# A change to a kernel

A Trainium2 kernel in Tile. Each change is traced through the code before it is run; then its result is given, and at the end why.

## The inputs

From the reference program:

~~~python
D_MODEL = 1024
BATCH = 1
SEQ = 512
DEPTH = 2
CHUNK = 64
LEFT_CHUNKS = 8
BAND = (LEFT_CHUNKS + 1) * CHUNK
HEAD_DIM = 64
N_HEADS_A = 8
N_HEADS_C = 8
WIDTH_A = N_HEADS_A * HEAD_DIM
WIDTH_C = N_HEADS_C * HEAD_DIM
POOL_WINDOWS = (2, 4, 8, 16)
N_POOL_GROUPS = 4
POOL_GROUP_DIM = 128
WIDTH_B = N_POOL_GROUPS * POOL_GROUP_DIM
REL_CLIP = 128
N_REL = 2 * REL_CLIP + 1
N_BRANCHES = 3
D_FF = 2816
Q_BLOCK = 128
N_MOD = 9
EPS = 1e-6
NEG_INF = -1e30
SPLIT_SIZES = (WIDTH_A, WIDTH_A, WIDTH_A, WIDTH_B, WIDTH_C, WIDTH_C, WIDTH_C, N_HEADS_C, N_BRANCHES * D_MODEL)
D_IN = sum(SPLIT_SIZES)
SPLIT_POINTS = tuple(int(p) for p in np.cumsum(SPLIT_SIZES)[:-1])
kernel_name = "hybrid_chunk_causal_encoder"
_drawn_inputs = setup_inputs
def setup_inputs(seed: int = 0) -> dict:
    key = jax.random.key(seed)
    ks = jax.random.split(key, 18)
    nrm = lambda k, shape, s: jax.random.normal(k, shape, jnp.float32) * s
    return {
        "x": nrm(ks[0], (BATCH, SEQ, D_MODEL), 1.0),
        "c": nrm(ks[1], (BATCH, D_MODEL), 1.0),
        "w_ada": nrm(ks[2], (DEPTH, D_MODEL, N_MOD * D_MODEL), 0.5 * D_MODEL ** -0.5),
        "b_ada": nrm(ks[3], (DEPTH, N_MOD * D_MODEL), 0.02),
        "norm_gain": 1.0 + nrm(ks[4], (DEPTH, 3, D_MODEL), 0.05),
        "ffn_w_gate": nrm(ks[5], (DEPTH, 2, D_MODEL, D_FF), D_MODEL ** -0.5),
        "ffn_w_up": nrm(ks[6], (DEPTH, 2, D_MODEL, D_FF), D_MODEL ** -0.5),
        "ffn_w_down": nrm(ks[7], (DEPTH, 2, D_FF, D_MODEL), D_FF ** -0.5),
        "w_in": nrm(ks[8], (DEPTH, D_MODEL, D_IN), D_MODEL ** -0.5),
        "qk_gain": 1.0 + nrm(ks[9], (DEPTH, 4, HEAD_DIM), 0.05),
        "rel_bias": nrm(ks[10], (DEPTH, N_HEADS_A, N_REL), 0.5),
        "forget_bias": 1.0 + 3.0 * jax.random.uniform(ks[11], (DEPTH, N_HEADS_C), jnp.float32),
        "w_pool": nrm(ks[12], (DEPTH, N_POOL_GROUPS, POOL_GROUP_DIM, POOL_GROUP_DIM), POOL_GROUP_DIM ** -0.5),
        "pool_scale": 1.0 + nrm(ks[13], (DEPTH, WIDTH_B), 0.05),
        "w_branch": nrm(ks[14], (DEPTH, N_BRANCHES, WIDTH_A, D_MODEL), WIDTH_A ** -0.5),
        "w_out": nrm(ks[15], (DEPTH, D_MODEL, D_MODEL), D_MODEL ** -0.5),
    }
def setup_inputs(seed=0):
    import zlib
    import numpy as np
    out = dict(_drawn_inputs(seed))
    spreads = {}
    factors = {'norm_gain': 2.765, 'qk_gain': 8.0, 'rel_bias': 4.331, 'pool_scale': 5.154}
    for name, (base, spread) in spreads.items():
        noise = np.random.default_rng([zlib.crc32(name.encode()), seed]).standard_normal(out[name].shape)
        drawn = base * np.exp(spread * noise) if base else spread * noise
        out[name] = __import__('jax').numpy.asarray(drawn.astype(out[name].dtype))
    for name, factor in factors.items():
        out[name] = (out[name] * factor).astype(out[name].dtype)
    return out
~~~

## The kernel

This version passes the check below. Parts that the changes do not touch are left out, as marked.

~~~python
import contextlib
import numpy as np
import concourse.bass as bass
import concourse.tile as tile
from concourse import mybir
from concourse.masks import make_identity
F32 = mybir.dt.float32
F32R = mybir.dt.float32r
I32 = mybir.dt.int32
AF = mybir.ActivationFunctionType
ALU = mybir.AluOpType
AX = mybir.AxisListType
P = 128
T = 512
D = 1024
KD = D // P
FF = 2816
KF = FF // P
L = 2
H = 8
HD = 64
NT = T // P
EPS = 1e-6
NEG = -1e30
BIG = 3.0e38
WINDOWS = (2, 4, 8, 16)
FVOFF = (0, 128, 384, 768)
FVLEN = 1280
def encoder_kernel(tc, xT, c, w_ada, b_ada, gains, w_gate, w_up, w_down, w_qkv, w_f, w_ubg,
# ... lines 30 to 32 left out
    def open_pool(**kw):
        p = tc.tile_pool(**kw)
        pools.append(p)
        return p.__enter__()
    cp = open_pool(name="consts", bufs=1)
    sb = open_pool(name="sb", bufs=1)
# ... lines 39 to 42 left out
    NB, NRAW = 17, 2
    def nm(s):
        uid[0] += 1
        return f"{s}_{uid[0]}"
    def st(shape, dt, tag, bufs):
        return sb.tile(shape, dt, tag=tag, bufs=bufs, name=nm(tag))
    WIDE, ENTRY, NARROW = 0, 8, 16
    def duo(shape, tag="w", place=WIDE):
        if tag == "ptb":
            st([P, 8], F32, "pad", 1)
            t, place = st([P, 4 * T], F32R, tag, 2), 0
            st([P, 16], F32, "pad2", 1)
        else:
            t = st([P, 4 * T + 64], F32R, tag, 3)
        n = int(np.prod(shape))
        parts = []
        for base in (0, 2 * T):
            v = t[:, base + place:base + place + n]
            if len(shape) == 2:
                v = v.rearrange("p (a b) -> p a b", a=shape[0])
            elif len(shape) == 3:
                v = v.rearrange("p (a b c) -> p a b c", a=shape[0], b=shape[1])
            parts.append(v)
        return parts
    def acc(shape=(P, T)):
        return ps.tile(list(shape), F32, tag="acc", bufs=4, name=nm("acc"))
    def mmt(shape=(P, T)):
        return ps.tile(list(shape), F32, tag="mm", bufs=4, name=nm("mm"))
    def blk(tag, dt=F32R):
        bufs = {"xv": 4, "v2": 4, "b": NB}[tag]
        return st([P, 2, T], dt, tag, bufs)
    def t1(cols=T):
        return st([P, cols], F32, "t1", 2)
    def t2(cols=T):
        return st([P, cols], F32, "t2", 3)
# ... lines 78 to 80 left out
    class Task:
        def __init__(self, due, fn, group=None):
            self.due, self.fn, self.group = due, fn, group
        def run(self):
            fn, self.fn = self.fn, None
            if fn is not None:
                fn()
    def later(delay, fn, group=None):
        t = Task(pe[0] + delay, fn, group)
        tasks.append(t)
        return t
    def poll(everything=False, group=None):
        if polling[0]:
            return
        polling[0] = True
        while True:
            ready = [t for t in tasks if t.fn is None or everything or t.due <= pe[0]
                     or (group is not None and t.group == group)]
            if not ready:
                break
            t = min(ready, key=lambda z: z.due)
            tasks.remove(t)
            t.run()
        polling[0] = False
    def triple(o, lh, ll, rh, rl, start, stop):
        poll()
        mm(o, lh, rh, start=start, stop=False)
        mm(o, lh, rl, start=False, stop=False)
        mm(o, ll, rh, start=False, stop=stop)
        pe[0] += 3.0 * max(o.shape[-1], 256) / T
    def add_product(o, lefts, rights, start):
        for k, ((lh, ll), (rh, rl)) in enumerate(zip(lefts, rights)):
            poll()
            mm(o, lh, rh, start=start and k == 0, stop=False, skip_group_check=True)
            mm(o, lh, rl, start=False, stop=False, skip_group_check=True)
            mm(o, ll, rh, start=False, stop=k == 3, skip_group_check=True)
            pe[0] += 3.0 * HALF / T
    ident = cp.tile([P, P], F32, name="ident")
    make_identity(nc, ident)
    ones = cp.tile([P, P], F32, name="ones")
    nc.vector.memset(ones, 1.0)
    silc = [st([P, D], F32, "b", NB)]
    sil_dram = dr.tile([1, D], F32, name="sil_dram")
# ... lines 124 to 142 left out
    badac = cp.tile([P, L, 9, KD], F32, name="badac")
    nc.sync.dma_start(badac, b_ada)
    gainc = cp.tile([P, L, 3, KD], F32, name="gainc")
    nc.sync.dma_start(gainc, gains)
    qkgc = cp.tile([P, L, 4], F32, name="qkgc")
    psc = cp.tile([P, L, 4], F32, name="psc")
    fbc = cp.tile([H, L], F32, name="fbc")
    icnt = cp.tile([P, 4, 16], F32, name="icnt")
    qg8 = cp.tile([P, L, 4], F32, name="qg8")
    def late_inputs():
        for tile_, src in ((qkgc, qk_gain), (psc, pool_scale), (fbc, fbias), (icnt, inv_cnt)):
            nc.sync.dma_start(tile_, src)
        nc.sync.dma_start(sil_dram, crow)
        nc.vector.tensor_scalar(qg8, qkgc, HD ** -0.5, None, op0=ALU.mult)
    hhi = cp.tile([P, KD, T], F32R, name="hhi")
    hlo = cp.tile([P, KD, T], F32R, name="hlo")
    x_dram = dr.tile([4, P, 2 * T], F32, name="x_dram")
    fv_dram = [dr.tile([H, FVLEN], F32, name=f"fv_dram{l}") for l in range(L)]
    last = {}
    @contextlib.contextmanager
    def after(what):
        if what in last:
            with tc.issue_after(last[what]):
                yield
        else:
            yield
    modc, apre = badac, gainc
    def mod_step(l, j, d, tag="raw"):
        raw = st([P, D], F32, tag, {"v2": 4, "raw": NRAW, "b": NB}[tag])
        with after("dma"):
            nc.sync.dma_start(raw, w_ada[l, j, d])
        dot = lambda: mod_dot(raw, l, j, d)
        return dot() if in_start[0] else dot
    def mod_dot(raw, l, j, d):
        m = modc[:, l, j, d:d + 1]
        with after("norm"):
# ... lines 179 to 194 left out
    mod_tag = ["v2"]
    loaded = []
    def mod_pop(behind=1):
        mod_flush(behind)
        if mod_ptr[0] < len(mod_queue):
            loaded.append(mod_step(*mod_queue[mod_ptr[0]], mod_tag[0]))
            mod_ptr[0] += 1
    def mod_due(l, j, count):
        return min(len(mod_queue), (l * 9 + j) * 8 + count - 16)
    def mod_flush(behind=0):
        while len(loaded) > behind:
            loaded.pop(0)()
    def mod_need(l, j, count=KD):
        due = mod_due(l, j, count)
        while mod_ptr[0] < due:
            mod_pop(2)
        while mod_ptr[0] - len(loaded) < due:
            loaded.pop(0)()
    MOD_RATE = [1.0]
    in_ffn = [True]
# ... lines 215 to 217 left out
    def behind(engine):
        if engine in gate:
            with tc.issue_after(gate[engine]):
                yield
        else:
            yield
    def side_work(side=True):
        mod_flush()
        if quiet[0] > 0:
            quiet[0] -= 1
            if quiet[0] == 0:
                gate.clear()
        elif side and in_ffn[0] and mod_tag[0] != "raw":
            mod_credit[0] += MOD_RATE[0]
            while mod_credit[0] >= 1.0:
                mod_credit[0] -= 1.0
                mod_pop()
    def wchunk(src, shape, side=True, spare=None, lo_eng=None, place=WIDE):
        lo_eng = lo_eng or nc.vector
        side_work(side)
        raw = st([P] + list(shape), F32, *(("b", NB) if spare else ("raw", NRAW)))
# ... lines 239 to 255 left out
        for _ in range(3):
# ... lines 257 to 265 left out
    def rsqrt(v, n):
        return list(rsqrt_steps(v, n))[-1]
    def xd(d):
        return x_blocks[d // 2][:, d % 2, :]
    HALF = T // 2
    class Norm:
        def __init__(self, l, s, xtag):
            self.l, self.s, self.xtag = l, s, xtag
            self.ssum = st([P, T], F32, "ssum", 1)
            self.xa = [None] * 4
            self.work = [None, None]
            self.state = [0, 0]
            self.pieces = [[], []]
        def sq(self, d, hs):
# ... lines 280 to 295 left out
            nc.scalar.activation(self.xa[d // 2][:, d % 2, cols], x, AF.Identity, scale=apre[:, self.l, self.s, d:d + 1])
        def front(self, hs, bank):
            if self.state[hs] > 0:
                return
            self.state[hs] = 1
            w = self.work[hs]
            pv = bank((P, 2))
            for t in range(2):
                mm(pv[:, t:t + 1], w[:, t * P:(t + 1) * P], ones[:, 0:1], start=True, stop=True)
            v = st([P, 2], F32, "nt_v", 2)
            nc.vector.tensor_scalar(v, pv, 1.0 / D, EPS, op0=ALU.mult, op1=ALU.add)
            r = rsqrt(v, 2)
            for t in range(2):
                nc.vector.tensor_scalar(w[:, HALF + t * P:HALF + (t + 1) * P], ident, r[:, t:t + 1], None, op0=ALU.mult)
        def back(self, hs, bank):
            self.back_start(hs, bank)
            while self.pieces[hs]:
                self.pieces[hs].pop(0)()
        def back_start(self, hs, bank):
# ... lines 315 to 322 left out
            def piece(d):
                b = modc[:, self.l, 3 * self.s, d:d + 1]
                t = self.xa[d // 2][:, d % 2, cols]
                nc.vector.tensor_tensor(t, rb, t, op=ALU.mult)
                hi = hhi[:, d, cols]
                a_ins = nc.scalar.activation(hi, t, AF.Identity, bias=b)
                v_ins = nc.vector.scalar_tensor_tensor(hlo[:, d, cols], t, b, hi.bitcast(F32),
                                                       op0=ALU.add, op1=ALU.subtract)
                gate["scalar"], gate["vector"] = a_ins.ins, v_ins.ins
                last["norm"] = v_ins.ins
            self.pieces[hs] = [lambda d=d: piece(d) for d in range(KD)]
            for d in range(KD):
                later(STEP * d, lambda d=d: self.pieces[hs].pop(0)() if len(self.pieces[hs]) == KD - d else None)
    def split_to(hi, lo, src):
        nc.scalar.copy(hi, src)
        nc.vector.tensor_tensor(lo, src, hi.bitcast(F32), op=ALU.subtract)
    def k_outer(chunk_src, nch, lhs_rhs, before_last=None):
        if before_last is None:
            parts, nheld = [(None, slice(0, T), [acc() for _ in range(4)])], 2
        else:
            parts = [(hs, slice(hs * HALF, (hs + 1) * HALF), [b((P, HALF)) for _ in range(4)])
                     for hs, b in enumerate((mmt, acc))]
            nheld = 3
        def go(part, j, chunks):
            _, cols, accs = part
            for c, hi, lo in chunks:
                for kk in range(2):
                    a, b, x, y = lhs_rhs(hi[:, kk, :], lo[:, kk, :], 2 * c + kk, j)
                    triple(accs[j], a, b, x[:, cols], y[:, cols], start=(c == 0 and kk == 0),
                           stop=(c == nch - 1 and kk == 1))
        held = []
# ... lines 354 to 368 left out
        for part in parts:
            for j in range(4):
                go(part, j, held[:-2])
            for j in range(4):
                go(part, j, held[-2:])
                yield j, part[0], part[2][j]
    def residual_tail(d, hs, acc_j, gate, nxt):
        cols = slice(0, T) if hs is None else slice(hs * HALF, (hs + 1) * HALF)
        x = xd(d)[:, cols]
        nc.vector.scalar_tensor_tensor(x, acc_j, gate, x, op0=ALU.mult, op1=ALU.add)
        if nxt is not None:
            nxt.norm.sq(d, hs)
            if d == KD - 1 and hs == 0:
                later(FRONT, lambda: nxt.norm.front(0, mmt))
                later(BACK, lambda: nxt.norm.back_start(0, mmt))
    FRONT, BACK, FRONT1, BACK1 = 8, 24, 16, 28
    FRONT2, BACK2 = 16, 28
    STEP = 3
    T_FIRST, T_STEP = 40, 16
    T_FIRST1, T_STEP1 = 8, 7
    FIRST, SECOND = slice(0, HALF), slice(HALF, T)
    def minus(o, a, b):
        nc.vector.tensor_tensor(o, a, b, op=ALU.subtract)
    class Blocks:
        def __init__(self, xa=None, bias=None):
            self.xa, self.bias = xa, bias
            self.full, self.parts = [None] * 4, [None] * 4
            steps = ((self.h, 0), (self.h, 2), (self.t1_t3, 0), (self.split, 0), (self.t2_t4, 0), (self.split, 2))
            self.todo = [lambda fn=fn, i=i + m: fn(i) for m in range(2) for fn, i in steps]
        def schedule(self, start, step):
            count = len(self.todo)
            for i in range(count):
                later(start + step * i, lambda i=i: self.todo.pop(0)() if len(self.todo) == count - i else None)
        def finish(self):
            while self.todo:
                self.todo.pop(0)()
        def h(self, q):
            if self.xa is None:
                self.full[q] = blk("v2", F32)
                k = slice(2 * q, 2 * q + 2)
                nc.vector.tensor_tensor(self.full[q], hhi[:, k, :].bitcast(F32), hlo[:, k, :].bitcast(F32), op=ALU.add)
            else:
                self.full[q] = self.xa[q]
                for a in range(2):
                    t = self.full[q][:, a, :]
                    nc.scalar.activation(t, t, AF.Identity, bias=self.bias[:, 2 * q + a:2 * q + a + 1])
        def t1_t3(self, m):
            b1, b2 = self.full[m], self.full[m + 2]
            minus(b1[:, :, FIRST], b1[:, :, SECOND], b1[:, :, FIRST])
            minus(b1[:, :, SECOND], b2[:, :, SECOND], b1[:, :, SECOND])
        def t2_t4(self, m):
            b1, b2 = self.full[m], self.full[m + 2]
            minus(b2[:, :, SECOND], b2[:, :, SECOND], b1[:, :, FIRST])
            minus(b2[:, :, FIRST], b2[:, :, FIRST], b2[:, :, SECOND])
        def split(self, q):
            self.parts[q] = blk("b"), blk("b")
            split_to(*self.parts[q], self.full[q])
        def operand(self, name):
            if name[0] == "B":
                k0 = 4 * (int(name[1]) - 1)
                cols = (FIRST, SECOND)[int(name[2]) - 1]
                return [(hhi[:, k0 + k, cols], hlo[:, k0 + k, cols]) for k in range(4)]
            q0, cols = {"T1": (0, FIRST), "T3": (0, SECOND), "T4": (2, FIRST), "T2": (2, SECOND)}[name]
            return [tuple(part[:, k % 2, cols] for part in self.parts[q0 + k // 2]) for k in range(4)]
    class Seven:
        def __init__(self, srcs, place):
            top, low = srcs
            self.place = place
            self.u = st([P, 2, 4, P], F32, "raw", NRAW)
            self.v = st([P, 2, 4, P], F32, "v2", 4)
            for tile_, parts in ((self.u, (low[:, :4], top[:, :4])), (self.v, (low[:, 4:], top[:, 4:]))):
                side_work()
                for i, part in enumerate(parts):
                    last["dma"] = nc.sync.dma_start(tile_[:, i], part).ins
        def put(self, name, pair, src):
            setattr(self, name, pair)
            act_(lambda: nc.scalar.copy(pair[0], src))
            vec_(lambda: nc.vector.tensor_tensor(pair[1], src, pair[0].bitcast(F32), op=ALU.subtract))
        def s1(self):
            vec_(lambda: nc.vector.tensor_tensor(self.u[:, 0], self.u[:, 0], self.v[:, 0], op=ALU.add))
        def a11(self):
            self.put("a", duo((4, P), "w", self.place), self.u[:, 1])
        def s234(self):
            vec_(lambda: nc.vector.tensor_tensor(self.u[:, 1], self.u[:, 0], self.u[:, 1], op=ALU.subtract))
            self.s34 = st([P, 2, 4, P], F32, "pta", 1)
            s2 = self.u[:, 1].unsqueeze(1).to_broadcast([P, 2, 4, P])
            vec_(lambda: nc.vector.tensor_tensor(self.s34, self.v, s2, op=ALU.subtract))
        def pair12(self):
            self.put("p12", duo((2, 4, P), "ptb"), self.u)
        def second(self):
            self.put("b", duo((2, 4, P), "w", self.place), self.v)
        def pair34(self):
            self.put("p34", duo((2, 4, P), "ptb"), self.s34)
        def prepare(self):
            for step in (self.s1, self.a11, self.s234, self.pair12, self.second, self.pair34):
                step()
        def left(self, name):
            if name == "A11":
                return [(self.a[0][:, k], self.a[1][:, k]) for k in range(4)]
            pair, i = {"A22": (self.b, 0), "A12": (self.b, 1), "S1": (self.p12, 0), "S2": (self.p12, 1),
                       "S3": (self.p34, 0), "S4": (self.p34, 1)}[name]
            return [(pair[0][:, i, k], pair[1][:, i, k]) for k in range(4)]
    order = {}
    def in_order(engine, fn):
        if engine in order:
            with tc.issue_after(order[engine]):
                order[engine] = fn().ins
        else:
            order[engine] = fn().ins
    act_ = lambda fn: in_order("act", fn)
    vec_ = lambda fn: in_order("vec", fn)
    def stretch(pairs, blocks, acts):
        srcs = [s for pair in pairs for s in pair]
        order.clear()
        todo = [Seven(srcs[n], ENTRY if n == 0 else NARROW) for n in range(2)]
        todo[0].prepare()
        tens = lambda o, a, b, op: vec_(lambda: nc.vector.tensor_tensor(o, a, b, op=op))
        snap = lambda o, src: act_(lambda: nc.scalar.copy(o, src))
        def use(up, half, part, silu, product):
            cols = slice(half * HALF, (half + 1) * HALF)
            if up:
                tens(product[:, cols], part, silu[:, cols], ALU.mult)
            else:
                act_(lambda: nc.scalar.activation(silu[:, cols], part, AF.Silu))
        def high(pr):
            a = blk("b")
            acts.append(a)
            snap(a[:, 0, :], pr)
            return a, pr
        def low(a, pr):
            tens(a[:, 1, :], pr, a[:, 0, :].bitcast(F32), ALU.subtract)
        before = None
        for n in range(len(srcs)):
            up = n % 2
            now = todo.pop(0)
            nxt = todo[0] if todo else None
            if n + 2 < len(srcs):
                todo.append(Seven(srcs[n + 2], NARROW))
            x, y, w = [(mmt if up else acc)((P, HALF)) for _ in range(3)]
            c = st([P, 3, HALF], F32, "v2", 4)
# ... lines 509 to 552 left out
    def apply(parts, func, **kw):
        o = t1(T)
        n = T // len(parts)
        for i, p in enumerate(parts):
            nc.scalar.activation(o[:, i * n:(i + 1) * n], p, func, **kw)
        return o
    class Ffn:
        def __init__(self, l, s):
            self.l, self.s, self.ms = l, s, 2 * s
            self.norm = self.early = None
        def gate_up(self, which, n, **kw):
            return wchunk((w_gate, w_up)[which][self.l, self.s, n], (KD, P), **kw)
        def prefetch(self, xtag):
            mod_need(self.l, 3 * self.ms + 1)
            self.norm = Norm(self.l, self.ms, xtag)
        def prefetch_weights(self):
            self.pre = [self.gate_up(0, 0, spare="ptb"), self.gate_up(1, 0, spare="ptb"), self.gate_up(0, 1, spare="b")]
        def unit(self, o, w, cols=slice(0, T), ks=range(KD)):
            for k in ks:
                triple(o[:, cols], w[0][:, k, :], w[1][:, k, :], hhi[:, k, cols], hlo[:, k, cols],
                       k == 0, k == KD - 1)
        def act(self, n, pg, pu, sg=None):
            if sg is None:
                sg = apply([pg], AF.Silu)
            pr = t2(T)
            parts = pu if isinstance(pu, list) else [pu]
            m = T // len(parts)
            for i, p in enumerate(parts):
                cols = slice(i * m, (i + 1) * m)
                nc.vector.tensor_tensor(pr[:, cols], p, sg[:, cols], op=ALU.mult)
            a = blk("b")
            split_to(a[:, 0, :], a[:, 1, :], pr)
            return a
        def run(self, nxt):
            l, s, ms = self.l, self.s, self.ms
            in_ffn[0] = True
            mod_tag[0] = "v2"
            parts = ((0, 6), (6, 8), (14, 8))
            for part, (f0, nf) in enumerate(parts):
# ... lines 592 to 638 left out
                for c0 in (0, T):
                    def src(c):
                        r0 = (f0 + 2 * c) * P
                        return w_down[l, s, r0:r0 + 2 * P, c0:c0 + T].rearrange("(k p) c -> p k c", p=P)
                    def ops(hi, lo, kt, j):
                        return (hi[:, j * P:(j + 1) * P], lo[:, j * P:(j + 1) * P],
                                acts[kt][:, 0, :], acts[kt][:, 1, :])
# ... lines 646 to 702 left out
            def product(d, w):
                for n in range(3):
                    for which in range(2):
                        i = 3 * which + n
                        triple(pgs[n][which], w[0][:, i, :], w[1][:, i, :], hhi[:, d, :], hlo[:, d, :],
                               d == 0, d == KD - 1)
# ... lines 709 to 719 left out
    def qkv_chunk(l, col, c, **kw):
        return wchunk(w_qkv[l, 2 * c * P:(2 * c + 2) * P, col * T:(col + 1) * T]
                      .rearrange("(k p) c -> p k c", p=P), (2, T), **kw)
    def proj(l, col, evac, pre=None, norm=None):
        accs = [acc() for _ in range(NT)]
        def three(t, k, hi, lo):
            tk = slice(t * P, (t + 1) * P)
            triple2(accs[t], hhi[:, k, tk], hlo[:, k, tk], hi, lo, k == 0, k == KD - 1)
# ... lines 728 to 753 left out
        held = [(c, *qkv_chunk(l, col, c)) for c in (2, 3)]
# ... lines 755 to 760 left out
    def triple2(o, lh, ll, rh, rl, start, stop):
        triple(o, lh, ll, rh, rl, start, stop)
    def proj_v(l, col, tag, res):
        vt = [None] * NT
        def evac(t, a):
            b = st([P, H, 2, HD], F32R, tag, 4)
            a3 = a.rearrange("p (h d) -> p h d", h=H)
            for odd in range(2):
                hi, lo = b[:, odd::2, odd, :], b[:, odd::2, 1 - odd, :]
                split_to(hi, lo, a3[:, odd::2, :])
            vt[t] = b
        yield from proj(l, col, evac)
        res.extend(vt)
    def proj_qk(l, col, gcol, is_q, res, pre=None, norm=None):
        lows = []
        qs = []
        def evac(t, a):
            if t == 0:
                qs.extend((st([P, NT, T], F32, "ptb", 2), st([P, NT, H], F32, "qss", 1)))
            qn, ss = qs
            nc.scalar.copy(qn[:, t, :], a)
            sq = t2(T)
            nc.scalar.activation(sq, a, AF.Square)
            nc.vector.tensor_reduce(ss[:, t, :], sq.rearrange("p (h d) -> p h d", h=H), axis=AX.X, op=ALU.add)
        yield from proj(l, col, evac, pre, norm)
        qn, ss = qs
        norm_of = {}
        def first():
            v = st([P, NT * H], F32, "nt_v32", 2)
            nc.vector.tensor_scalar(v, ss.rearrange("p t h -> p (t h)"), 1.0 / HD, EPS, op0=ALU.mult, op1=ALU.add)
            norm_of["steps"] = rsqrt_steps(v, NT * H)
            next(norm_of["steps"])
        def step():
            norm_of["r"] = next(norm_of["steps"])
        def scale(t):
            q3 = qn[:, t, :].rearrange("p (h d) -> p h d", h=H)
            r = norm_of["r"][:, t * H:(t + 1) * H].unsqueeze(2).to_broadcast([P, H, HD])
            nc.vector.tensor_tensor(q3, q3, r, op=ALU.mult)
# ... lines 799 to 819 left out
        todo = [first, step, step, step] + [lambda t=t: scale(t) for t in range(NT)]
# ... lines 821 to 824 left out
        def ready(p):
            if len(todo) >= 4 - p:
                if heads[0] < (Q_GATE if is_q else K_GATE)[p]:
                    later(8, lambda: ready(p))
                else:
                    while len(todo) >= 4 - p:
                        todo.pop(0)()
# ... lines 832 to 835 left out
    TURN = 52
    PACE = 5
    Q_GATE, K_GATE = (2, 3, 4, 5), (6, 7, 8, 9)
    def finish_turns(upto=3):
        for todo in turns:
            while len(todo) >= 4 - upto:
                todo.pop(0)()
    def forget(l):
        raw = st([P, KD, H], F32, "yl", 1)
# ... lines 845 to 874 left out
    def causal(dg):
        nc.gpsimd.affine_select(dg, dg, pattern=[[-1, P]], base=0, channel_multiplier=1,
                                compare_op=ALU.is_ge, fill=NEG)
    def strip_a(l, h):
        s = st([P, 768], F32, "strip", 2)
        nc.sync.dma_start(s[:, :T], rel[l, h])
        yield
        nc.gpsimd.memset(s[0:64, T - 64:T], NEG)
        r = [s[:, T - (i + 1) * P:T] for i in range(NT)]
        yield r
        yield r
        yield r
    def strip_c(l, h):
# ... lines 888 to 898 left out
        yield r + [z]
    def attention(qs, ks, vs, strip, ys, filler, budget, group):
        open_pt = {}
        def logits(h, i, strips):
# ... lines 903 to 922 left out
        def turn(h, i, pr):
# ... lines 924 to 937 left out
            if c == 1:
                later(LAG_V, lambda: weigh(h, half, pt), group)
        def weigh(h, half, pt):
            p, off = divmod(h, 2)
            rows = slice(off * HD, off * HD + HD)
# ... lines 943 to 957 left out
            nc.scalar.copy(y[rows, 0, cols], yl[rows, :])
            nc.gpsimd.tensor_tensor(y[rows, 1, cols], yl[rows, :], y[rows, 0, cols].bitcast(F32), op=ALU.subtract)
            pe[0] += 1.0 * nj
        ahead = strip(0)
        next(ahead)
        for h in range(H):
# ... lines 964 to 966 left out
            for i in range(NT):
# ... lines 968 to 973 left out
                if i == NT - 1:
                    heads[0] += 1
                poll()
                goal = pe[0] + budget
                while filler is not None and pe[0] < goal:
                    if next(filler, "end") == "end":
                        filler = None
                poll()
        if filler is not None:
            for _ in filler:
                pass
    LAG_T, LAG_V = 30, 14
    def pool_in(l, g):
        hi, lo = wchunk(w_ubg[l, g], (KD, P))
        pu = acc()
        for k in range(KD):
            triple(pu, hi[:, k, :], lo[:, k, :], hhi[:, k, :], hlo[:, k, :], k == 0, k == KD - 1)
        u = st([P, T + 16], F32, "b", NB)
        nc.gpsimd.memset(u[:, :16], 0.0)
        nc.scalar.copy(u[:, 16:], pu)
        return u
    def pool_front(l, g, u):
        w = WINDOWS[g]
        cur = u
        step = 1
        while step < w:
            nx = st([P, T + 16], F32, "strip", 2)
            nc.gpsimd.memset(nx[:, :16], 0.0)
            nc.vector.tensor_tensor(nx[:, 16:], cur[:, 16:], cur[:, 16 - step:T + 16 - step], op=ALU.add)
            cur = nx
            step *= 2
        hd = st([P, 16], F32, "hd", 1)
        nc.vector.tensor_tensor(hd, cur[:, 16:32], icnt[:, g, :], op=ALU.mult)
        df = st([P, T], F32, "ssum", 1)
        nc.vector.scalar_tensor_tensor(df[:, 16:], cur[:, 32:], 1.0 / w, u[:, 32:], op0=ALU.mult, op1=ALU.subtract)
        nc.vector.tensor_tensor(df[:, :16], hd, u[:, 16:32], op=ALU.subtract)
        b = st([P, 2, T], F32R, "ptb", 2)
        split_to(b[:, 0, :], b[:, 1, :], df)
        return b
    def pool_back(l, g, b, wp, ys):
        py = acc()
        triple(py, wp[0][:, g, :], wp[1][:, g, :], b[:, 0, :], b[:, 1, :], True, True)
        y = blk("b")
        sc = psc[:, l, g:g + 1]
        nc.scalar.activation(y[:, 0, :], py, AF.Identity, scale=sc)
        nc.vector.scalar_tensor_tensor(y[:, 1, :], py, sc, y[:, 0, :].bitcast(F32), op0=ALU.mult, op1=ALU.subtract)
        ys.append(y)
    def wpool_load(l):
        raw = st([P, 4, P], F32, "t1", 2)
        nc.sync.dma_start(raw, w_pool[l].rearrange("g c e -> c g e"))
        w = st([P, 2, 4, P], F32R, "pta", 1)
        split_to(w[:, 0], w[:, 1], raw)
        return w[:, 0], w[:, 1]
    def merge_units(l, n, ys, put):
        wb = [None]
        gates = {}
        def gate_of(d):
            if d % 2 == 0:
                wb[0] = wchunk(w_branch[l, n, d:d + 2].rearrange("a p k c -> p a k c"), (2, 4, P))
            gh, gl = wchunk(w_ubg[l, 4 + n * KD + d], (KD, P))
            pg = gates[d] = acc()
            for k in range(KD):
                triple(pg, gh[:, k, :], gl[:, k, :], hhi[:, k, :], hlo[:, k, :], k == 0, k == KD - 1)
                yield
        for d in range(KD):
            if d not in gates:
                yield from gate_of(d)
            if n == 0 and d == 0:
                yield from gate_of(1)
            pg = gates[d]
            bh, bl = wb[0]
            th = t1(T)
            nc.scalar.activation(th, pg, AF.Tanh, scale=0.5)
            pb = acc()
            if n == 0 and d == 0:
                poll(group="a")
            for k in range(4):
                triple(pb, bh[:, d % 2, k, :], bl[:, d % 2, k, :], ys[k][:, 0, :], ys[k][:, 1, :], k == 0, k == 3)
                yield
            put(d, pb, th)
    def drain(*gens):
        for it in gens:
            for _ in it:
                pass
    class Mixer:
        def __init__(self, l):
            self.l = l
        def prefetch(self, xtag):
            mod_need(self.l, 4)
            self.norm = Norm(self.l, 1, xtag)
        def prefetch_weights(self):
            self.pre = [qkv_chunk(self.l, 0, c, spare=t) for c, t in enumerate(("ptb", "ptb", "b"))]
        def run(self, nxt):
            l = self.l
            in_ffn[0] = False
            for b in range(4):
                nc.gpsimd.dma_start(x_dram[b], x_blocks[b].rearrange("p a t -> p (a t)"))
            g = qkgc[:, l, :]
            g8 = qg8[:, l, :]
            qa, ka, va, qc, kc, vc = [], [], [], [], [], []
            ya, yb, yc = [], [], []
            drain(proj_qk(l, 0, g8[:, 0:1], True, qa, self.pre, self.norm),
                  proj_qk(l, 1, g[:, 1:2], False, ka), forget(l),
                  proj_v(l, 2, "xv", va))
            finish_turns()
            turns.clear()
            heads[0] = 0
            def fill_a():
                yield from proj_qk(l, 3, g8[:, 2:3], True, qc)
                yield from proj_qk(l, 4, g[:, 3:4], False, kc)
                yield from proj_v(l, 5, "v2", vc)
            attention(qa, ka, va, lambda h: strip_a(l, h), ya, fill_a(), FILL_A, "a")
            m = []
            def put_a(d, pb, th):
                if d % 2 == 0:
                    m.append(blk("xv", F32))
                nc.vector.scalar_tensor_tensor(m[d // 2][:, d % 2, :], th, 1.0, pb, op0=ALU.add, op1=ALU.mult)
            def put_c(d, pb, th):
                md = m[d // 2][:, d % 2, :]
                tmp = t2(T)
                nc.vector.scalar_tensor_tensor(tmp, th, 1.0, pb, op0=ALU.add, op1=ALU.mult)
                nc.gpsimd.tensor_tensor(md, md, tmp, op=ALU.add)
            mh = []
            def put_b(d, pb, th):
                put_c(d, pb, th)
                b = blk("v2" if d < 4 else "b")
                split_to(b[:, 0, :], b[:, 1, :], m[d // 2][:, d % 2, :])
                mh.append(b)
            ubs = {}
            def fill_c():
                yield from merge_units(l, 0, ya, put_a)
            attention(qc, kc, vc, lambda h: strip_c(l, h), yc, fill_c(), FILL_C, "c")
            finish_turns()
            turns.clear()
            poll(True)
            silc[0] = st([P, D], F32, "b", NB)
            nc.sync.dma_start(silc[0], sil_dram.broadcast_to([P, D]))
            wp = wpool_load(l)
            mc = merge_units(l, 2, yc, put_c)
            us = []
            def pooled(gi):
                b = pool_front(l, gi, us[gi])
                later(30, lambda: pool_back(l, gi, b, wp, yb))
            for gi in range(4):
                us.append(pool_in(l, gi))
                later(28, lambda gi=gi: pooled(gi))
            in_ffn[0], mod_tag[0], MOD_RATE[0] = True, "b", 1.2
            drain(mc)
            poll(True)
            mb = merge_units(l, 1, yb, put_b)
            drain(mb)
            in_ffn[0], mod_tag[0] = False, "raw"
            for b in range(4):
                xb = blk("xv", F32)
                nc.sync.dma_start(xb, x_dram[b].rearrange("p (a t) -> p a t", a=2))
                x_blocks[b] = xb
            mod_need(l, 5)
            for c0 in (0, T):
                def src(c):
                    return w_out[l, 2 * c * P:(2 * c + 2) * P, c0:c0 + T].rearrange("(k p) c -> p k c", p=P)
                def ops(hi, lo, kt, j):
                    return (hi[:, j * P:(j + 1) * P], lo[:, j * P:(j + 1) * P], mh[kt][:, 0, :], mh[kt][:, 1, :])
                if c0 == 0:
                    nxt.prefetch("b")
                for j, hs, o in k_outer(src, 4, ops, nxt.prefetch_weights if c0 else None):
                    d = c0 // P + j
                    residual_tail(d, hs, o, modc[:, l, 5, d:d + 1], nxt)
    FILL_A, FILL_C = 9.0, 9.0
    phases = []
    for l in range(L):
        phases += [Ffn(l, 0), Mixer(l), Ffn(l, 1)]
    for i, ph in enumerate(phases):
        ph.run(phases[i + 1] if i + 1 < len(phases) else None)
    poll(True)
    for p in reversed(pools):
        p.__exit__(None, None, None)
_NAMES = ["xT", "c", "w_ada", "b_ada", "gains", "w_gate", "w_up", "w_down", "w_qkv", "w_f", "w_ubg",
          "qk_gain", "rel", "fbias", "w_pool", "pool_scale", "w_branch", "w_out", "inv_cnt", "w_first"]
def _layout(i):
    a = {k: np.asarray(v) for k, v in i.items()}
# ... lines 1154 to 1158 left out
    r["gains"] = a["norm_gain"].reshape(L, 3, KD, P).transpose(3, 0, 1, 2)
    tiles = lambda w: w.reshape(w.shape[:-2] + (KD, P, w.shape[-1] // P, P))
    r["w_gate"] = tiles(a["ffn_w_gate"]).transpose(0, 1, 4, 3, 2, 5)
    r["w_up"] = tiles(a["ffn_w_up"]).transpose(0, 1, 4, 3, 2, 5)
    r["w_down"] = a["ffn_w_down"]
    w = a["w_in"]
# ... lines 1165 to 1167 left out
    r["w_ubg"] = tiles(ubg).transpose(0, 3, 2, 1, 4)
# ... lines 1169 to 1178 left out
    first = [a[n][0, 0, :, :3 * P] for n in ("ffn_w_gate", "ffn_w_up")]
    r["w_first"] = np.concatenate(first, axis=1).reshape(KD, P, 6, P)
    return [np.ascontiguousarray(r[n]) for n in _NAMES]
def kernel(**inputs):
# ... lines 1183 to 1188 left out
    for name, a in zip(_NAMES, _layout(inputs)):
        arrays[f"in_{name}_dram"] = a
        args.append(nc.dram_tensor(f"in_{name}_dram", a.shape, _mybir.dt.from_np(a.dtype), kind="ExternalInput").ap())
    args.append(nc.dram_tensor("out_0_dram", (P, KD, T), _mybir.dt.from_np(np.dtype("float32")),
# ... lines 1193 to 1199 left out
~~~

## The check

Each version is built for the chip and then run in the instruction-level simulator with its race detector on. The run must end, and the outputs must be finite and agree with the reference within bounds. A version can fail by a data race, a semaphore race, a deadlock, NaN or inf, wrong values, a read of memory that it has not written, or a refusal by the build. The simulator fills memory that was never written with NaN and refuses most reads of bytes that still belong to an earlier tile. Tile gives a tile its slot at its first write; tiles of one tag take their slots in the order in which the code first writes them, while other ready work may be reordered; a deadlock over slots is found when the kernel is built.

## Change 1, to the kernel above

~~~diff
--- before.py
+++ after.py
@@ -431,11 +431,11 @@
             q0, cols = {"T1": (0, FIRST), "T3": (0, SECOND), "T4": (2, FIRST), "T2": (2, SECOND)}[name]
             return [tuple(part[:, k % 2, cols] for part in self.parts[q0 + k // 2]) for k in range(4)]
     class Seven:
-        def __init__(self, srcs, place):
+        def __init__(self, srcs, place, vtag="v2", stag="pta"):
             top, low = srcs
-            self.place = place
+            self.place, self.stag = place, stag
             self.u = st([P, 2, 4, P], F32, "raw", NRAW)
-            self.v = st([P, 2, 4, P], F32, "v2", 4)
+            self.v = st([P, 2, 4, P], F32, vtag, {"v2": 4, "b": NB}[vtag])
             for tile_, parts in ((self.u, (low[:, :4], top[:, :4])), (self.v, (low[:, 4:], top[:, 4:]))):
                 side_work()
                 for i, part in enumerate(parts):
@@ -450,7 +450,7 @@
             self.put("a", duo((4, P), "w", self.place), self.u[:, 1])
         def s234(self):
             vec_(lambda: nc.vector.tensor_tensor(self.u[:, 1], self.u[:, 0], self.u[:, 1], op=ALU.subtract))
-            self.s34 = st([P, 2, 4, P], F32, "pta", 1)
+            self.s34 = st([P, 2, 4, P], F32, self.stag, {"v2": 4, "pta": 1}[self.stag])
             s2 = self.u[:, 1].unsqueeze(1).to_broadcast([P, 2, 4, P])
             vec_(lambda: nc.vector.tensor_tensor(self.s34, self.v, s2, op=ALU.subtract))
         def pair12(self):
@@ -999,24 +999,28 @@
         while step < w:
             nx = st([P, T + 16], F32, "strip", 2)
             nc.gpsimd.memset(nx[:, :16], 0.0)
-            nc.vector.tensor_tensor(nx[:, 16:], cur[:, 16:], cur[:, 16 - step:T + 16 - step], op=ALU.add)
+            vec_(lambda nx=nx, cur=cur, step=step: nc.vector.tensor_tensor(
+                nx[:, 16:], cur[:, 16:], cur[:, 16 - step:T + 16 - step], op=ALU.add))
             cur = nx
             step *= 2
         hd = st([P, 16], F32, "hd", 1)
-        nc.vector.tensor_tensor(hd, cur[:, 16:32], icnt[:, g, :], op=ALU.mult)
+        vec_(lambda: nc.vector.tensor_tensor(hd, cur[:, 16:32], icnt[:, g, :], op=ALU.mult))
         df = st([P, T], F32, "ssum", 1)
-        nc.vector.scalar_tensor_tensor(df[:, 16:], cur[:, 32:], 1.0 / w, u[:, 32:], op0=ALU.mult, op1=ALU.subtract)
-        nc.vector.tensor_tensor(df[:, :16], hd, u[:, 16:32], op=ALU.subtract)
-        b = st([P, 2, T], F32R, "ptb", 2)
-        split_to(b[:, 0, :], b[:, 1, :], df)
+        vec_(lambda: nc.vector.scalar_tensor_tensor(df[:, 16:], cur[:, 32:], 1.0 / w, u[:, 32:], op0=ALU.mult,
+                                                    op1=ALU.subtract))
+        vec_(lambda: nc.vector.tensor_tensor(df[:, :16], hd, u[:, 16:32], op=ALU.subtract))
+        b = blk("b")
+        act_(lambda: nc.scalar.copy(b[:, 0, :], df))
+        vec_(lambda: nc.vector.tensor_tensor(b[:, 1, :], df, b[:, 0, :].bitcast(F32), op=ALU.subtract))
         return b
     def pool_back(l, g, b, wp, ys):
-        py = acc()
+        py = mmt()
         triple(py, wp[0][:, g, :], wp[1][:, g, :], b[:, 0, :], b[:, 1, :], True, True)
         y = blk("b")
         sc = psc[:, l, g:g + 1]
-        nc.scalar.activation(y[:, 0, :], py, AF.Identity, scale=sc)
-        nc.vector.scalar_tensor_tensor(y[:, 1, :], py, sc, y[:, 0, :].bitcast(F32), op0=ALU.mult, op1=ALU.subtract)
+        act_(lambda: nc.scalar.activation(y[:, 0, :], py, AF.Identity, scale=sc))
+        vec_(lambda: nc.vector.scalar_tensor_tensor(y[:, 1, :], py, sc, y[:, 0, :].bitcast(F32), op0=ALU.mult,
+                                                    op1=ALU.subtract))
         ys.append(y)
     def wpool_load(l):
         raw = st([P, 4, P], F32, "t1", 2)
@@ -1024,7 +1028,7 @@
         w = st([P, 2, 4, P], F32R, "pta", 1)
         split_to(w[:, 0], w[:, 1], raw)
         return w[:, 0], w[:, 1]
-    def merge_units(l, n, ys, put):
+    def merge_units(l, n, ys, put, tiles=KD):
         wb = [None]
         gates = {}
         def gate_of(d):
@@ -1035,7 +1039,7 @@
             for k in range(KD):
                 triple(pg, gh[:, k, :], gl[:, k, :], hhi[:, k, :], hlo[:, k, :], k == 0, k == KD - 1)
                 yield
-        for d in range(KD):
+        for d in range(tiles):
             if d not in gates:
                 yield from gate_of(d)
             if n == 0 and d == 0:
@@ -1051,6 +1055,63 @@
                 triple(pb, bh[:, d % 2, k, :], bl[:, d % 2, k, :], ys[k][:, 0, :], ys[k][:, 1, :], k == 0, k == 3)
                 yield
             put(d, pb, th)
+    def merge_pairs(l, jobs, first, blocks, extra):
+        gates = lambda n, d: [w_ubg[l, 4 + n * KD + d + i] for i in range(2)]
+        tens = lambda o, a, b, op: vec_(lambda: nc.vector.tensor_tensor(o, a, b, op=op))
+        snap = lambda o, src: act_(lambda: nc.scalar.copy(o, src))
+        todo = [first, Seven(gates(*jobs[1][:2]), ENTRY, stag="v2")]
+        for q, (n, d, ys, put) in enumerate(jobs):
+            now = todo.pop(0)
+            nxt = todo[0] if todo else None
+            if q + 2 < len(jobs):
+                todo.append(Seven(gates(*jobs[q + 2][:2]), ENTRY, stag="v2"))
+            x, y, w = [acc((P, HALF)) for _ in range(3)]
+            c = st([P, 3, HALF], F32, "v2", 4)
+            th = [t1(T), t1(T)]
+            go = lambda o, left, right, start: add_product(o, now.left(left), blocks.operand(right), start)
+            def tanh(i, half, part):
+                o = th[i][:, half * HALF:(half + 1) * HALF]
+                act_(lambda: nc.scalar.activation(o, part, AF.Tanh, scale=0.5))
+            go(x, "A11", "B11", True)
+            if nxt:
+                nxt.s1()
+            snap(y, x)
+            if nxt:
+                nxt.a11()
+                nxt.s234()
+            go(w, "S1", "T1", True)
+            snap(c[:, 2], w)
+            go(x, "S2", "T2", False)
+            snap(c[:, 0], x)
+            raw = st([P, 2, 4, P], F32, "raw", NRAW)
+            nc.sync.dma_start(raw, w_branch[l, n, d:d + 2].rearrange("a p k c -> p a k c"))
+            wb = duo((2, 4, P))
+            snap(wb[0], raw)
+            tens(wb[1], raw, wb[0].bitcast(F32), ALU.subtract)
+            if nxt:
+                nxt.pair12()
+            go(y, "A12", "B21", False)
+            go(x, "S3", "T3", False)
+            snap(c[:, 1], x)
+            go(w, "S4", "B22", False)
+            tens(c[:, 1], c[:, 1], c[:, 2], ALU.add)
+            tens(c[:, 0], w, c[:, 0], ALU.add)
+            tanh(0, 0, y)
+            tanh(0, 1, c[:, 0])
+            if nxt:
+                nxt.pair34()
+            go(x, "A22", "T4", False)
+            tanh(1, 0, x)
+            tanh(1, 1, c[:, 1])
+            if nxt:
+                nxt.second()
+            for i in range(2):
+                pb = mmt()
+                for k in range(4):
+                    triple(pb, wb[0][:, i, k, :], wb[1][:, i, k, :], ys[k][:, 0, :], ys[k][:, 1, :], k == 0, k == 3)
+                put(d + i, pb, th[i])
+                if extra:
+                    extra.pop(0)()
     def drain(*gens):
         for it in gens:
             for _ in it:
@@ -1091,14 +1152,19 @@
             def put_c(d, pb, th):
                 md = m[d // 2][:, d % 2, :]
                 tmp = t2(T)
-                nc.vector.scalar_tensor_tensor(tmp, th, 1.0, pb, op0=ALU.add, op1=ALU.mult)
+                vec_(lambda: nc.vector.scalar_tensor_tensor(tmp, th, 1.0, pb, op0=ALU.add, op1=ALU.mult))
                 nc.gpsimd.tensor_tensor(md, md, tmp, op=ALU.add)
-            mh = []
+            mh, waiting = [], []
+            def split_merged():
+                md, b = waiting.pop(0)
+                act_(lambda: nc.scalar.copy(b[:, 0, :], md))
+                vec_(lambda: nc.vector.tensor_tensor(b[:, 1, :], md, b[:, 0, :].bitcast(F32), op=ALU.subtract))
             def put_b(d, pb, th):
                 put_c(d, pb, th)
-                b = blk("v2" if d < 4 else "b")
-                split_to(b[:, 0, :], b[:, 1, :], m[d // 2][:, d % 2, :])
-                mh.append(b)
+                if waiting:
+                    split_merged()
+                mh.append(blk("v2" if d == 5 else "b"))
+                waiting.append((m[d // 2][:, d % 2, :], mh[-1]))
             ubs = {}
             def fill_c():
                 yield from merge_units(l, 0, ya, put_a)
@@ -1106,23 +1172,30 @@
             finish_turns()
             turns.clear()
             poll(True)
+            wp = wpool_load(l)
+            blocks = Blocks()
+            blocks.schedule(4, 7)
+            us = [pool_in(l, gi) for gi in range(4)]
+            order.clear()
+            first = Seven([w_ubg[l, 4 + 2 * KD + 2 + i] for i in range(2)], ENTRY, "b", "v2")
+            for n, _ in enumerate(merge_units(l, 2, yc, put_c, 2)):
+                if n == 11:
+                    blocks.finish()
+                    first.prepare()
+            bs = []
+            def front(gi):
+                return lambda: bs.append(pool_front(l, gi, us[gi]))
+            def back(gi):
+                return lambda: pool_back(l, gi, bs[gi], wp, yb)
+            def both(*steps):
+                return lambda: [step() for step in steps]
+            extra = [both(front(0), front(1)), both(back(0), back(1)), front(2), back(2), front(3), back(3)]
+            jobs = [(2, d, yc, put_c) for d in (2, 4, 6)] + [(1, d, yb, put_b) for d in (0, 2, 4, 6)]
+            merge_pairs(l, jobs, first, blocks, extra)
+            split_merged()
+            poll(True)
             silc[0] = st([P, D], F32, "b", NB)
             nc.sync.dma_start(silc[0], sil_dram.broadcast_to([P, D]))
-            wp = wpool_load(l)
-            mc = merge_units(l, 2, yc, put_c)
-            us = []
-            def pooled(gi):
-                b = pool_front(l, gi, us[gi])
-                later(30, lambda: pool_back(l, gi, b, wp, yb))
-            for gi in range(4):
-                us.append(pool_in(l, gi))
-                later(28, lambda gi=gi: pooled(gi))
-            in_ffn[0], mod_tag[0], MOD_RATE[0] = True, "b", 1.2
-            drain(mc)
-            poll(True)
-            mb = merge_units(l, 1, yb, put_b)
-            drain(mb)
-            in_ffn[0], mod_tag[0] = False, "raw"
             for b in range(4):
                 xb = blk("xv", F32)
                 nc.sync.dma_start(xb, x_dram[b].rearrange("p (a t) -> p a t", a=2))
~~~

### Trace

1. Hunks, in order.
 - `Seven.__init__`: new `vtag`, `stag`; `v` may come from tag "b", `s34` from "v2". `u` stays `"raw", NRAW`.
 - `pool_front`: vector work goes through `vec_`, the copy through `act_`; the result moves from "ptb" to `blk("b")`.
 - `pool_back`: `py` moves from `acc` to `mmt`; evacuation goes through the chains.
 - `merge_units`: `tiles` limits the output tiles.
 - `merge_pairs` (new): three `acc` tiles, `c` in "v2", a `raw` tile for `w_branch`, `wb` from `duo` ("w"), two `t1`, one `mmt` per output.
 - `put_c`, `put_b`: chained; `mh` in "b", except d == 5 in "v2"; the split is deferred by one.
 - `Mixer.run`: `wp` loaded early, `Blocks`, four `us`, `order.clear()`, `first`, a two-tile `merge_units`, then `merge_pairs`; `silc` is reloaded afterwards; the mod-rate lines go.

2. Operand names. `Blocks()` has `xa is None`, so `h` fills `full[q]` from `hhi` and `hlo`, which are complete before the mixer. `operand("T1")` and the other T names read `parts`, written by `split`. `blocks.finish()` runs at n == 11, before `merge_pairs`. That trip is the last `yield` of d = 0: eight gate yields (0..7), then four product yields (8..11). Gates are `(KD, P)` tiles of `w_ubg`, so `low[:, :4]` is `[P, 4, P]`, matching `self.u[:, i]`. Every operand is written before it is read.

3. Arithmetic order. Does `y` receive A11·B11 + A12·B21? `go(x, "A11", "B11", True)`, `snap(y, x)`, then `go(y, "A12", "B21", False)` adds onto a ScalarE-written bank. The Trainium skill's PSUM page says a matmul without `first_mm` adds only where the written bit is set, and ScalarE does not set it. What `y`'s bank holds depends on the earlier tile in it; the full matching lines in `stretch` are left out. This stays open as a secondary question and is not decided here.

4. Tag "b", 17 slots. Before the pairs: `parts` 8, `yc` 4, `us` 4, `first.v` 1, total 17. `first.v` goes free after `prepare`. `front(0)` raises 16 to 17 and frees `us[0]`; `front(1)` takes that slot. The two backs replace `bs` with `yb`. After six extras: 8 + 4 `yb` + 4 `yc` = 16. With `yc` finished, 12. Then `mh` 0..4 gives 17, d = 5 goes to "v2", and d = 6 and 7 come after the last block product, when the eight `parts` are free. The tag closes exactly.

5. Tag "w", 3 slots. Trip 0: `first.a`, `first.b`, then `nxt.a`, then `wb`. `first.a` is last read by `go(x, "A11", "B11", True)`, before `wb`. `nxt.second()` needs `first.b`'s slot, last read by `go(x, "A22", "T4", False)`, which stands earlier. Trip 1: the new `a` and the new `wb` take the slots of the old `a` and of trip 0's `wb`. It closes.

6. Tag "v2", 4 slots. Trip 0: S1.v, S2.v, `c`, and S1.s34, four in all. `first.s34` ended in `prepare`. S1.v ends in `second`, S1.s34 in `pair34`. Trip 1's S3.v takes a slot freed by trip 0. It closes.

7. Tag "raw", with `NB, NRAW = 17, 2`. Before the loop, `first.u` ends with `first.prepare()`. The list is `todo = [first, Seven(gates(*jobs[1][:2]), ENTRY, stag="v2")]`, so S1.u is written by DMA. In trip q = 0, `now` is `first`, `nxt` is S1, and q + 2 = 2 < 7, so `todo.append(Seven(...))` writes S2.u. Both slots now belong to S1.u and S2.u. Then `raw = st([P, 2, 4, P], F32, "raw", NRAW)` and its `dma_start` ask for a third tile. Which slot can it get?

8. Readers of S1.u: `s1`, `a11`, `s234` and `pair12`, the last by `self.put("p12", duo((2, 4, P), "ptb"), self.u)`. The first three stand before the `w_branch` load. `pair12` stands after it:
 `snap(wb[0], raw)`; `tens(wb[1], raw, wb[0].bitcast(F32), ALU.subtract)`; `if nxt: nxt.pair12()`.
 So S1.u is still held when `raw` needs a slot. S2.u is held longer: its first reader, `s1`, is in trip 1.

9. Could the scheduler run `pair12` ahead of `snap(wb[0], raw)`? Both go through `act_`, that is `in_order("act", fn)`, which places each instruction inside `tc.issue_after(order[engine])` of the previous one. `put` uses `act_` for its copy and `vec_` for its subtract. The ACT copy of `pair12` therefore must issue after `snap(wb[0], raw)`, and its subtract after the `tens` that reads `raw`. `order.clear()` ran earlier and nothing clears it within the trip. The reordering is forbidden.

10. Could S2.u step aside? Tiles of one tag are first written in code order, and S2's DMA precedes the `w_branch` DMA in code, so `raw` cannot take its slot first. The "b" option of `vtag` concerns only `v`, and `u` has no other tag. The wait thus closes on itself: the `w_branch` DMA waits for S1.u's slot; that release waits for `pair12`'s copy; that copy waits for `snap(wb[0], raw)`; that snap waits for the DMA. No product or extra breaks the circle.

11. Check of the count against the passing code: `stretch` also keeps two `Seven` objects with `u` in "raw", but its visible lines request no third "raw" tile; its lines 509 to 552 are left out. In `merge_units`, `wchunk` raws sit beside only `first.u`, so one slot turns over. The third tile in a trip is new with `merge_pairs`.

12. Remaining places. `acc` carries three of four banks, and `mmt` takes `pb` and `py`. `pta` now holds only `wp`, with `s34` moved to "v2". Deferred splits: `split_merged()` after the pairs handles d = 7. `silc` returns before `mod_need(l, 5)`; the mixer's `in_ffn[0] = False` keeps `side_work` from new mod loads meanwhile. The deletion of the "raw" setting leaves `mod_tag` as it was at mixer entry, which is not fully visible. Of these, `pb`, the split for d = 7 and the return of `silc` come after the circle.

13. Ranking. The slot circle on "raw" in trip 0 of `merge_pairs` holds on every schedule, as the code order of first writes and the `act_` chain are both fixed. It is met when the kernel is built, before any value exists, so the question about PSUM bits in step 3 comes later if at all. The forecast is a deadlock over slots reported by the build.

Verdict before the run: it deadlocks (chance of passing: 5 in 100).

### Result

The version deadlocked.

~~~text
DeadlockException: Deadlock detected!
Tile xv_1627_8613 (needed by I-8614, InstDMACopy from kernel.py::1201) is waiting for a slot of tag 'xv' of pool 'sb' (bufs=4); all of that tag's slots are held by xv_1115_6058, xv_1169_6266, xv_1255_6589, xv_1341_6912.
Tile strip_1466_7549 (needed by I-7550, InstMemset from kernel.py::1001) is waiting for a slot of tag 'strip' of pool 'sb' (bufs=2); all of that tag's slots are held by strip_1461_7535, strip_1465_7546.
Tile raw_1440_7388 (needed by I-7390, InstDMACopy from kernel.py::442) is waiting for a slot of tag 'raw' of pool 'sb' (bufs=2); all of that tag's slots are held by raw_1432_7334, raw_1438_7382.
Tile w_1433_7336 (needed by I-7337, InstTensorCopy from kernel.py::248) is waiting for a slot of tag 'w' of pool 'sb' (bufs=3); all of that tag's slots are held by w_1416_7263, w_1422_7312, w_1427_7323.
If the tiles on a line above must be live at the same time, raise bufs= for their tag or give some of them another tag.
  line 1267, in kernel: with _tile.TileContext(nc) as tc:
~~~

## Trying a fix

The root is line `w`, missed by step 5, which starts at trip 0. Counting names back from front(0)'s strip_1461 makes w_1416 the `w_branch` pair, w_1422 and w_1427 `first.a` and `first.b`, and raw_1432/w_1433 gate 1's chunk. At `n == 11`, `first.prepare()` takes two slots beside the branch pair before gate 1 is loaded; gate 1 needs a fourth. The branch pair waits for output 1, `first` for `merge_pairs`. S2.u (raw_1440) waits on raw_1432; `strip` and `xv` follow. Preparing at `n == 19`, after gate 1's last product, leaves gate slots to reuse. Steps 7 to 10's `raw` circle is a second slip: S1.u and S2.u hold both slots until a `pair12` chained behind the branch split, so here `pair12` is moved ahead of it.

~~~diff
--- before.py
+++ after.py
@@ -1084,4 +1084,6 @@
             go(x, "S2", "T2", False)
             snap(c[:, 0], x)
+            if nxt:
+                nxt.pair12()
             raw = st([P, 2, 4, P], F32, "raw", NRAW)
             nc.sync.dma_start(raw, w_branch[l, n, d:d + 2].rearrange("a p k c -> p a k c"))
@@ -1089,6 +1091,4 @@
             snap(wb[0], raw)
             tens(wb[1], raw, wb[0].bitcast(F32), ALU.subtract)
-            if nxt:
-                nxt.pair12()
             go(y, "A12", "B21", False)
             go(x, "S3", "T3", False)
@@ -1180,5 +1180,5 @@
             first = Seven([w_ubg[l, 4 + 2 * KD + 2 + i] for i in range(2)], ENTRY, "b", "v2")
             for n, _ in enumerate(merge_units(l, 2, yc, put_c, 2)):
-                if n == 11:
+                if n == 19:
                     blocks.finish()
                     first.prepare()
~~~

At `n == 19` both gate slots of `w` await only products already issued, and `first` takes them beside the branch pair. The moved `pair12` needs the `ptb` slot of the current `p12`, whose S1 and S2 products stand earlier; it then frees a `raw` slot. No tile is added. The remaining risk is later: seven `mh` tiles in `b` beside the next norm and prefetched weights, and modulation loads under a tag set in left-out lines. Chance of passing: 66 in 100.

The patched version passed the check.

The pass confirms that three `w` slots suffice with `first.prepare()` at `n == 19`; the patched version was not run on a chip. The patch cures both circles for the check, though neither hunk was run alone. Matching w_1433 to gate 1 rests partly on left-out lines of `wchunk`. Given up are preparation during gate 1's products and a `w_branch` load ahead of `pair12`. Calling `prepare()` after the loop would also clear gate 1.

## Why change 1 failed

By the builder's rules, a slot changes hands only after its holder's last use, and first writes of one tag keep code order. Work resumed later in a generator can thus starve on tiles taken at its pause. Before the change no `Seven` tiles were taken at a pause of `merge_units`.

For "raw" the chain adds a second rule: a release that is chained behind the waiting load's reader cannot serve that load.

On a chip. The build stops while the instructions are being ordered, so no program exists and nothing reaches a chip.

The trace in hindsight. The forecast of a deadlock was right, but by a wrong cause first: steps 7 to 10 blame "raw" in trip 0, while the reported circle starts earlier, in `merge_units`. Step 5's "It closes" is false for the tag as a whole: it omits output tile 1. Step 7's "Both slots now belong to S1.u and S2.u" is false in the run: S2.u still waits. Step 13's forecast of a deadlock at the build holds, though it names the later circle. The "raw" circle follows from the code but was not run alone; the patched version lacks it. Step 12's "`pta` now holds only `wp`" is false: `stretch` keeps the default `stag="pta"`. Step 2's "complete before the mixer" is not shown: `residual_tail` schedules only half 0 of the norm, and `self.norm` is handed to the mixer's first `proj_qk`. Step 3's doubt stays open for a chip; the patched version keeps those lines.

To carry over. When work that takes tiles is placed at a pause of a generator, count the slots of each shared tag at that pause together with those the generator still holds and those it takes on resuming, before counting the following loop.
